# A change to a kernel

A Trainium2 kernel in Tile. Each change is traced through the code before it is run; then its result is given, and at the end why.

## The inputs

From the reference program:

~~~python
D_MODEL = 1024
BATCH = 1
SEQ = 256
DEPTH = 2
GRID_W = 64
NA_HEADS = 8
NA_HEAD_DIM = 64
NA_WIN_R = 8
NA_WIN_C = 16
NA_W = NA_HEADS * NA_HEAD_DIM
MLA_HEADS = 4
MLA_Q_RANK = 384
MLA_KV_RANK = 256
MLA_NOPE = 128
MLA_ROPE = 64
MLA_V = 128
MLA_QK = MLA_NOPE + MLA_ROPE
MLA_W = MLA_HEADS * MLA_V
GQA_HEADS = 8
GQA_KV_HEADS = 2
GQA_HEAD_DIM = 64
GQA_WINDOW = 128
GQA_Q_W = GQA_HEADS * GQA_HEAD_DIM
GQA_KV_W = GQA_KV_HEADS * GQA_HEAD_DIM
BLOCK = 128
N_BRANCH = 3
D_FF = 2816
CONV_W = 3
ROPE_THETA = 10000.0
EPS = 1e-6
NEG_INF = -1e30
IN_SPLITS = (3 * NA_W, MLA_Q_RANK, MLA_KV_RANK, MLA_ROPE, GQA_Q_W, 2 * GQA_KV_W, N_BRANCH * D_MODEL)
IN_W = 3 * NA_W + MLA_Q_RANK + MLA_KV_RANK + MLA_ROPE + GQA_Q_W + 2 * GQA_KV_W + N_BRANCH * D_MODEL
DEEPNORM_ALPHA = (2 * DEPTH) ** 0.25
DEEPNORM_BETA = (8 * DEPTH) ** -0.25
LN_EPS = 1e-5
ROPE_THETA_2 = 500000.0
ROPE_FRACTION = 4
RWKV_HEAD_DIM = 64
RWKV_DIM = D_MODEL // 2
RWKV_HEADS = RWKV_DIM // RWKV_HEAD_DIM
def setup_inputs(seed=0):
    out = dict(first_inputs(seed))
    for name, value in second_inputs(seed + 1).items():
        if name != "x":
            out[name + "_2"] = value
    return out
def setup_inputs(seed=0):
    import zlib
    import numpy as np
    out = dict(_drawn_inputs(seed))
    spreads = {}
    factors = {'b_gate': 8.0,
     'na_rpb': 3.345,
     'mla_qa_g': 8.0,
     'mla_kva_g': 6.646,
     'gqa_sink': 8.0,
     'ab_w_up_2': 8.0,
     'ab_a0_2': 8.0,
     'ab_k_k_2': 59.435,
     'ab_k_a_2': 23.604,
     'ab_lnx_g_2': 28.43,
     'ab_lnx_b_2': 26.437}
    for name, (base, spread) in spreads.items():
        noise = np.random.default_rng([zlib.crc32(name.encode()), seed]).standard_normal(out[name].shape)
        drawn = base * np.exp(spread * noise) if base else spread * noise
        out[name] = __import__('jax').numpy.asarray(drawn.astype(out[name].dtype))
    for name, factor in factors.items():
        out[name] = (out[name] * factor).astype(out[name].dtype)
    return out
~~~

## The kernel

This version passes the check below. Parts that the changes do not touch are left out, as marked.

~~~python
import itertools
import math
from contextlib import ExitStack
import numpy as np
import concourse.bass as bass
import concourse.tile as tile
from concourse import mybir
from concourse._compat import with_exitstack
F32 = mybir.dt.float32
F32R = mybir.dt.float32r
AF = mybir.ActivationFunctionType
OP = mybir.AluOpType
AX = mybir.AxisListType
PSUM = bass.MemoryType.PSUM
P = 128
T = 256
D = 1024
KT = D // P
NEG = -1e30
D_FF = 2816
IN_W = 6080
ALPHA = 4.0 ** 0.25
DECAY = math.exp(-0.5)
C_NAQ, C_NAK, C_NAV = 0, 512, 1024
C_CQ, C_KR = 1536, 2176
C_GQ, C_GKV, C_GATE = 2240, 2752, 3008
R_COLS = 1824
def _layout(parts):
    at, out = 0, {}
    for name, width in parts:
        out[name] = (at, width)
        at += width
    return out, at
CA, CA_W = _layout([("ident", 128), ("cos", 256), ("sin", 256), ("colmask", 64), ("band", 512)])
CB, CB_W = _layout([
# ... lines 36 to 39 left out
CB_RWKV, CB_DIL = CB["dil"][0], CB["cos2"][0]
def _const_a():
    a = np.zeros((P, CA_W), np.float32)
    def put(name, x):
        at, w = CA[name]
        a[:x.shape[0], at:at + w] = x.reshape(x.shape[0], w)
# ... lines 46 to 61 left out
def _const_b():
    a = np.zeros((P, CB_W), np.float32)
    f = np.float32
    def put(name, x):
        at, w = CB[name]
        a[:x.shape[0], at:at + w] = np.asarray(x, f).reshape(x.shape[0], w)
    def both(fn):
        q0 = np.arange(P)[:, None]
        m = [fn(q0, np.arange(P)[None, :]), fn(q0 + P, np.arange(T)[None, :])]
        return np.where(np.concatenate(m, 1), 0.0, NEG).astype(f)
    put("causal", both(lambda i, j: j <= i))
    put("dil", np.concatenate([
        both(lambda i, j: (j <= i) & (i - j <= 128)),
        both(lambda i, j: (j <= i) & ((i - j) % 4 == 0) & (i - j <= 512)),
        both(lambda i, j: (j <= i) & ((i - j) % 16 == 0) & (i - j <= 2048)),
    ], 1))
    s = np.arange(P)[:, None]
# ... lines 79 to 83 left out
    incl = u[:, None] <= u[None, :]
    two = lambda m: np.concatenate([m, m], 0)
    put("strict", -np.kron(np.eye(2), strict))
    put("incl", two(incl))
    def level(b):
        r, c = u[:, None], u[None, :]
        return (r // (2 * b) == c // (2 * b)) & (r % (2 * b) >= b) & (c % (2 * b) < b)
    put("levels", np.concatenate([np.kron(np.eye(2), level(b) + np.eye(64)) for b in (8, 16, 32)], 1))
    at = u[:, None] // 8 == u[None, :] // 8
    put("near", -two(strict & at).astype(f))
    put("eye8", np.arange(P)[:, None] % 8 == np.arange(8)[None, :])
    put("ones8", s // 8 == t // 8)
    half = 16
    inv = (f(500000.0) ** (-np.arange(half, dtype=f) / f(half))).astype(f)
    ang = np.arange(T, dtype=f)[:, None] * inv[None, :]
    cos, sin = np.cos(ang).astype(f).T, np.sin(ang).astype(f).T
    put("cos2", np.concatenate([cos, cos]))
    put("sin2", np.concatenate([-sin, sin]))
    return a
def _f(ap):
    return ap.bitcast(F32)
class Weights:
    def __init__(self, kt, n, parts):
        self.kt, self.n, self.parts = kt, n, parts
    def at(self, i, k, cols):
        return self.parts[k // self.n][i][:, k % self.n, cols]
class Core:
    def __init__(self, ctx, tc):
        self.tc, self.nc = tc, tc.nc
        e = ctx.enter_context
        self.cst = e(tc.tile_pool(name="cst", bufs=1))
        self.wp = e(tc.tile_pool(name="wp", bufs=3))
        self.act = e(tc.tile_pool(name="act", bufs=1))
        self.ps = e(tc.tile_pool(name="ps", bufs=1, space=PSUM))
        self.n_w = 0
    def lin(self, shape=(P, 2, T)):
        return self.ps.tile(list(shape), F32, name="lin", tag="lin", bufs=3)
    def bank(self, tag, shape, bufs=2):
        return self.ps.tile(list(shape), F32, name=tag, tag=tag, bufs=bufs)
    def weights(self, kt, cols, srcs):
        nc = self.nc
        raw = self.wp.tile([P, kt, cols], F32, name="raw", tag="raw", bufs=2)
        for dst, src in srcs:
            nc.sync.dma_start(dst(raw), src)
        n = max(1, 1024 // cols)
        parts = []
        for k0 in range(0, kt, n):
            m = min(n, kt - k0)
            src = raw[:, k0:k0 + m, :]
            hi = self.wp.tile([P, m, cols], F32R, name="whi", tag="whi", bufs=4)
            lo = self.wp.tile([P, m, cols], F32R, name="wlo", tag="wlo", bufs=4)
            nc.scalar.copy(hi, src)
            c = cols * m // 4 // 128 * 128
            s_, h_, l_ = (t.rearrange("p k c -> p (k c)") for t in (src, _f(hi), lo))
            if c:
                nc.gpsimd.tensor_tensor(l_[:, :c], s_[:, :c], h_[:, :c], op=OP.subtract)
            nc.vector.tensor_tensor(l_[:, c:], s_[:, c:], h_[:, c:], op=OP.subtract)
            parts.append((hi, lo))
        return Weights(kt, n, parts)
    def wcols(self, w, k0, kt, c0, cols):
        src = w[k0 * P:(k0 + kt) * P, c0:c0 + cols].rearrange("(k p) n -> p k n", p=P)
        return self.weights(kt, cols, [(lambda r: r, src)])
    def mm3(self, out, w, k, cols, x, xs, first, last, w_moves=False):
        for j, (a, b) in enumerate(((0, 0), (0, 1), (1, 0))):
            a_, b_ = w.at(a, k, cols), x[b][xs]
            if w_moves:
                a_, b_ = b_, a_
            self.nc.tensor.matmul(out, a_, b_, start=first and j == 0, stop=last and j == 2)
    def feat(self, out, w, col, x, k0=0, m=P):
        for k in range(w.kt):
            self.mm3(out, w, k, slice(col, col + m), x, (slice(None), k0 + k, slice(None)), k == 0, k == w.kt - 1)
    def tok(self, out, w, col, cols, x, t, k0=0, first=True, last=True):
        for k in range(w.kt):
            self.mm3(out, w, k, slice(col, col + cols), x, (slice(None), k0 + k, slice(t * P, (t + 1) * P)),
                     first and k == 0, last and k == w.kt - 1, True)
    def both(self, w, x):
        out = [self.bank("lin", (P, T), 3) for _ in range(2)]
        for k in range(w.kt):
            for f in range(2):
                self.mm3(out[f], w, k, slice(f * P, (f + 1) * P), x, (slice(None), k, slice(None)),
                         k == 0, k == w.kt - 1)
        return out
    def split(self, hi, lo, src):
        self.nc.scalar.copy(hi, src)
        self.nc.vector.tensor_tensor(lo, src, _f(hi), op=OP.subtract)
    def split_scaled(self, hi, lo, src, scale):
        nc = self.nc
        nc.scalar.activation(hi, src, AF.Copy, scale=scale)
        nc.vector.scalar_tensor_tensor(lo, src, scale, _f(hi), op0=OP.mult, op1=OP.subtract)
    def token_sums(self, tiles, w=1, sel=None):
        nc = self.nc
        p = self.bank("tr", (P, 2, w))
        sel = self.ones[:, 0:w] if sel is None else sel
        for t in range(2):
            for i, a in enumerate(tiles):
                nc.tensor.matmul(p[:, t, :], a[:, t * P:(t + 1) * P], sel, start=i == 0, stop=i == len(tiles) - 1)
        return p
    def rsqrt(self, sums, n, eps, w=1):
        nc = self.nc
        v = self.act.tile([P, 2, w], F32, name="var", tag="var", bufs=4)
        r = self.act.tile([P, 2, w], F32, name="rnat", tag="rnat", bufs=4)
        nc.vector.tensor_scalar(v, sums, 1.0 / n, eps, op0=OP.mult, op1=OP.add)
        nc.gpsimd.tensor_tensor(r, v, self.mhalf[:, None, 0:w].to_broadcast([P, 2, w]), op=OP.pow)
        return r
    def rows(self, c, name):
        nc = self.nc
        p = self.bank("tr", (P, T))
        for t in range(2):
            nc.tensor.transpose(p[:, t * P:(t + 1) * P], c[:, t, 0:1].to_broadcast([P, P]), self.ident)
        r = self.act.tile([P, T], F32, name=name, tag="rstd", bufs=3)
        nc.scalar.copy(r, p)
        return r
def bc(ap, n):
    return ap[:, None, :].to_broadcast([ap.shape[0], n, ap.shape[1]])
def back(ap):
    dims = [list(d) for d in ap.ap]
    step, n = dims[-1]
    return bass.AP(tensor=ap.tensor, offset=ap.offset + step * (n - 1), ap=dims[:-1] + [[-step, n]])
def cols_of(j):
    return slice(256 * j, 256 * j + 256)
def transpose(k, x, j):
    p = k.bank("tr", (P, 2, T))
    for t in range(2):
        for f in range(2):
            c = (2 * j + f) * P
            k.nc.tensor.transpose(p[:, f, t * P:(t + 1) * P], x[:, t, c:c + P], k.ident)
    return p
class Rms:
    def __init__(self, k, x, g):
        self.k, self.x, self.g = k, x, g
        self.hi = k.act.tile([P, KT, T], F32R, name="hh", tag="hh")
        self.lo = k.act.tile([P, KT, T], F32R, name="hl", tag="hl")
        self.ssq = k.act.tile([P, 2, 4], F32, name="ssq", tag="ssq", bufs=2)
    def feed(self, t, c, part=None):
        k, nc, x = self.k, self.k.nc, self.x
        j = c.start // 256
        xs = x[:, t, c]
        if part is not None:
            nc.vector.tensor_tensor(xs, part, xs, op=OP.add)
        sq = k.act.tile([P, 256], F32, name="sq", tag="sq", bufs=2)
        nc.scalar.activation(sq, xs, AF.Square, accum_out=self.ssq[:, t, j:j + 1])
        if t == 0:
            return
        p = transpose(k, x, j)
        for f in range(2):
            t = 2 * j + f
            k.split_scaled(self.hi[:, t, :], self.lo[:, t, :], p[:, f, :], self.g[:, t:t + 1])
    def end(self, eps=1e-6):
        k = self.k
        s = k.act.tile([P, 2, 1], F32, name="sums", tag="var", bufs=4)
        k.nc.vector.tensor_reduce(s, self.ssq[:, :, None, :], axis=AX.X, op=OP.add)
        self.rn = k.rsqrt(s, D, eps)
        self.r = k.rows(self.rn, "r")
        return self.r
def load_x(k, x):
    xt = k.act.tile([P, 2, D], F32, name="x", tag="x")
    for t in range(2):
        k.nc.sync.dma_start(xt[:, t, :], x[0, t * P:(t + 1) * P, :])
    return xt
def spread(k, v, b):
    k.nc.scalar.dma_start(b, bass.AP(tensor=v.tensor, offset=v.offset, ap=[[0, P], [1, D]]))
    return b
def columns(k, rows, name):
    nc = k.nc
    n = sum(r.shape[0] for r in rows)
    assert n <= P
    cols = k.cst.tile([P, n], F32, name=name)
    nat = k.act.tile([P, P], F32, name="vn", tag="vn", bufs=2)
    out, at = [], 0
    for r in rows:
        m = r.shape[0]
        nc.scalar.dma_start(nat[at:at + m, :], r)
        out.append(cols[:, at:at + m])
        at += m
    p = k.bank("tr", (P, P))
    nc.tensor.transpose(p[:, :n], nat[:n, :], k.ident[:n, :n])
    nc.vector.tensor_copy(cols, p[:, :n])
    return out
def rows_of(v):
    return v.rearrange("(n p) -> n p", p=P)
class First:
    def __init__(self, k, a):
        self.k, self.a = k, a
        self.cols = [{}, {}]
        self.cols[0]["norm1_g"], = columns(k, [rows_of(a["norm1_g"][0])], "cols0")
    def vectors(self):
        k, a = self.k, self.a
        nc = k.nc
        for l in range(2):
            d = self.cols[l]
            names = ["mla_qa_g", "mla_kva_g", "b_gate", "norm2_g", "conv_b"] + ["norm1_g"] * l
            d.update(zip(names, columns(k, [rows_of(a[n][l]) for n in names], f"cols{l}a")))
            w = columns(k, [rows_of(a["conv_w"][l, i]) for i in range(2)], f"cols{l}b")
            w += columns(k, [rows_of(a["conv_w"][l, 2])], f"cols{l}c")
            d["w0"], d["w1"], d["w2"] = w
            s = k.cst.tile([P, 8], F32, name=f"sink{l}")
            g = a["gqa_sink"]
            nc.scalar.dma_start(s, bass.AP(tensor=g.tensor, offset=g.offset + 8 * l, ap=[[0, P], [1, 8]]))
            ns = k.cst.tile([P, 8], F32, name=f"nsink{l}")
            nc.vector.tensor_scalar(ns, s, -1.0, None, op0=OP.mult)
            d["sink"], d["nsink"] = s, ns
    def evac(self, dst, ps, r, n=2, scale=None):
        nc = self.k.nc
        if scale is None:
            nc.vector.tensor_tensor(dst, ps, bc(r, n), op=OP.mult)
        else:
            nc.vector.scalar_tensor_tensor(dst, ps, scale, bc(r, n), op0=OP.mult, op1=OP.mult)
    def transposed(self, p_, rev=False):
        k, nc = self.k, self.k.nc
        tr = k.bank("tr", (P, 2, 2, P))
        for qt in range(2):
            for kt in range(2):
                nc.tensor.transpose(tr[:, kt, qt, :], p_[:, qt, kt * P:(kt + 1) * P], k.ident)
        pt = self.mp.tile([P, 2, 2, P], F32, name="pT", tag="pT", bufs=2)
        if rev:
            nc.scalar.copy(back(pt.rearrange("p k q t -> p k (q t)")), tr.rearrange("p k q t -> p k (q t)"))
        else:
            nc.scalar.copy(pt, tr)
        return pt
    def finish(self, y, wbr_rows=None):
        k, nc = self.k, self.k.nc
        yh = self.mp.tile([P, 4, T], F32R, name="yh", tag="yh", bufs=2)
        yl = self.mp.tile([P, 4, T], F32R, name="yl", tag="yl", bufs=2)
        for qt in range(2):
            tr = k.bank("tr", (P, 4, P))
            for f in range(4):
                nc.tensor.transpose(tr[:, f, :], y[:, qt, f * P:(f + 1) * P], k.ident)
            k.split(yh[:, :, qt * P:(qt + 1) * P], yl[:, :, qt * P:(qt + 1) * P], tr)
        return yh, yl
    def normalise(self, y, pv, qt, h0, n, d, extra=None):
        nc = self.k.nc
        rec = self.mp.tile([P, n], F32, name="rec", tag="rec", bufs=4)
        if extra is None:
            nc.vector.reciprocal(rec, pv[:, :, d])
        else:
            den = self.mp.tile([P, n], F32, name="den", tag="den", bufs=4)
            nc.vector.tensor_tensor(den, pv[:, :, d], extra, op=OP.add)
            nc.vector.reciprocal(rec, den)
        nc.vector.tensor_tensor(
            y[:, qt, h0 * d:(h0 + n) * d].rearrange("p (h d) -> p h d", d=d), pv[:, :, :d],
            rec[:, :, None].to_broadcast([P, n, d]), op=OP.mult)
    def rope(self, i0, n):
        k, nc = self.k, self.k.nc
        rin, sw = self.rin, self.rsw
        for a, b in ((0, 32), (32, 0), (64, 96), (96, 64)):
            nc.sync.dma_start(sw[a:a + 32, i0:i0 + n, :], rin[b:b + 32, i0:i0 + n, :])
        x, s = rin[:, i0:i0 + n, :], sw[:, i0:i0 + n, :]
        nc.gpsimd.tensor_tensor(x, x, bc(k.cos, n), op=OP.mult)
        nc.vector.tensor_tensor(s, s, bc(k.sin, n), op=OP.mult)
        nc.vector.tensor_tensor(x, x, s, op=OP.add)
    def small_rms(self, c, n, w):
        k, nc = self.k, self.k.nc
        sq = self.big((n, T), "csq")
        nc.scalar.activation(sq, c, AF.Square)
        rn = k.rsqrt(k.token_sums([sq[:, i, :] for i in range(n)]), w, 1e-6)
        return k.rows(rn, "rc"), rn
    def mixer(self, l, x, rms, then=None):
        k, nc, a, d = self.k, self.k.nc, self.a, self.cols[l]
        w_in = a["w_in"][l]
        with k.tc.tile_pool(name=f"mix{l}", bufs=1) as mp:
            self.mp = mp
            def big(shape, name, dt=F32):
                return mp.tile([P] + list(shape), dt, name=name, tag="big", bufs=8)
# ... lines 347 to 352 left out
            for i in range(3):
                c0 = C_CQ + 256 * i
                if i < 2:
                    w = k.wcols(w_in, 0, KT, c0, 256)
                else:
                    def src(c, n):
                        return w_in[:, c:c + n].rearrange("(k p) n -> p k n", p=P)
                    w = k.weights(KT, 256, [(lambda t: t[:, :, :192], src(c0, 192)),
                                            (lambda t: t[:, :, 192:], src(C_KR, 64))])
                ps = k.lin()
                k.feat(ps[:, 0, :], w, 0, h)
                k.feat(ps[:, 1, :], w, P, h)
                if r is None:
                    r = rms.end()
                    rn = rms.rn
                    if then:
                        then()
                if i < 2:
                    self.evac(ct[:, 2 * i:2 * i + 2, :], ps, r)
                else:
                    self.evac(ct[:, 4:5, :], ps[:, 0:1, :], r, 1)
                    self.evac(self.rin[:, 2:3, :], ps[:, 1:2, :], r, 1)
            chi = big((5, T), "chi", F32R)
            clo = big((5, T), "clo", F32R)
            for i in range(5):
                g = d["mla_qa_g"][:, i:i + 1] if i < 3 else d["mla_kva_g"][:, i - 3:i - 2]
                k.split_scaled(chi[:, i, :], clo[:, i, :], ct[:, i, :], g)
            rq, _ = self.small_rms(ct[:, 0:3, :], 3, 384)
# ... lines 381 to 385 left out
            vm = mp.tile([P, 2, 4, 129], F32, name="vm")
            nc.gpsimd.memset(vm[:, :, :, 128:129], 1.0)
            cq, ck = (chi[:, 0:3, :], clo[:, 0:3, :]), (chi[:, 3:5, :], clo[:, 3:5, :])
            def heads(src, kt, c0, n):
                return k.weights(kt, 4 * n, [
                    (lambda t, i=i: t[:, i, :].rearrange("p (h c) -> p h c", c=n), src[:, i, :, c0:c0 + n])
                    for i in range(kt)])
            w = heads(wuq, 3, 128, 64)
# ... lines 394 to 416 left out
            for i in range(2):
                srcs = []
                for half in range(2):
                    src = w_in[:, C_GQ + half * 256 + i * 128:C_GQ + half * 256 + i * 128 + 128]
                    srcs.append((half, src))
                w = k.weights(KT, 256, [
                    (lambda t, half=half, j=j: t[:, :, j * 128 + half * 64:j * 128 + half * 64 + 64],
                     src[:, j * 64:(j + 1) * 64].rearrange("(k p) n -> p k n", p=P))
                    for half, src in srcs for j in range(2)])
                ps = k.lin()
                for f in range(2):
# ... lines 428 to 431 left out
            vg = mp.tile([P, 2, 2, 65], F32, name="vg")
            nc.gpsimd.memset(vg[:, :, :, 64:65], 1.0)
            gk = mp.tile([P, 2, P], F32, name="gk")
# ... lines 435 to 445 left out
            y = mp.tile([P, 2, 512], F32, name="y_nat", tag="y_nat", bufs=1)
            sc_ = 192.0 ** -0.5
            for hp in range(2):
                pts = []
                for hh in range(2):
                    hd = 2 * hp + hh
                    rows = slice((hd % 2) * 64, (hd % 2) * 64 + 64)
                    s = k.bank("sc", (P, 2, T))
                    for qt in range(2):
                        q = slice(qt * P, (qt + 1) * P)
                        nc.tensor.matmul(s[:, qt, :], qn[:, hd, q], kn[:, hd, :], start=True, stop=False)
                        nc.tensor.matmul(s[:, qt, :], self.rin[rows, hd // 2, q], self.rin[rows, 2, :],
                                         start=False, stop=True)
                    mx = mp.tile([P, 2], F32, name="mx", tag="mx", bufs=4)
                    nm = mp.tile([P, 2], F32, name="nm", tag="nm", bufs=4)
                    nc.vector.tensor_reduce(mx, s, axis=AX.X, op=OP.max)
                    nc.vector.tensor_scalar(nm, mx, -sc_, None, op0=OP.mult)
                    pr = mp.tile([P, 2, T], F32, name="pr", tag="pr", bufs=3)
# ... lines 464 to 476 left out
            vn = mp.tile([P, 2, 8, 65], F32, name="vn_")
            nc.gpsimd.memset(vn[:, :, :, 64:65], 1.0)
            for dst, c0, sc in ((nq, C_NAQ, 0.125), (nk, C_NAK, None)):
                for j in range(2):
                    w = k.wcols(w_in, 0, KT, c0 + j * 256, 256)
                    ps = k.lin()
                    for f in range(2):
                        k.feat(ps[:, f, :], w, f * P, h)
                    o = dst[:, 2 * j:2 * j + 2, :]
                    self.evac(back(o) if dst is nq else o, ps, r, 2, sc)
            for j in range(2):
                w = k.wcols(w_in, 0, KT, C_NAV + j * 256, 256)
# ... lines 489 to 495 left out
            y = mp.tile([P, 2, 512], F32, name="y_nat", tag="y_nat", bufs=1)
            for kv in range(2):
                rows = slice(kv * 64, kv * 64 + 64)
                nm = mp.tile([P, 2, 4], F32, name="nmg", tag="nmg", bufs=2)
                pvs = None
                pts = []
                for j in range(4):
# ... lines 503 to 507 left out
                    pr = mp.tile([P, 2, T], F32, name="pr", tag="pr", bufs=3)
# ... lines 509 to 515 left out
                    pt = self.transposed(pr)
                    if pvs is None:
                        pvs = [k.bank("pv", (P, 4, 65), 1), k.bank("lin", (P, 4, 65), 3)]
                    for qt in range(2):
# ... lines 520 to 522 left out
                es = mp.tile([P, 2, 4], F32, name="es", tag="es", bufs=2)
# ... lines 524 to 533 left out
            for hg in range(2):
                nab = big((4, 6, 64), "nab")
                for odd in range(2):
                    for j in range(4):
                        src = bass.AP(tensor=rpb.tensor,
                                      offset=rpb.offset + l * 3720 + (hg * 4 + j) * 465 + (4 + odd) * 31 - 48,
                                      ap=[[1, 64], [31, 6], [1, 64]])
                        nc.sync.dma_start(nab[odd * 64:odd * 64 + 64, j, :, :], src)
                nabf = nab.rearrange("p h r c -> p (h r) c")
                nc.gpsimd.tensor_tensor(nabf, nabf, k.colmask[:, None, :].to_broadcast([P, 24, 64]), op=OP.add)
                nabs.append(nab)
            y = mp.tile([P, 2, 512], F32, name="y_nat", tag="y_nat", bufs=1)
            for hg in range(2):
                pvs = None
                for j in range(4):
                    hd = 4 * hg + j
                    rows = slice((hd % 2) * 64, (hd % 2) * 64 + 64)
                    s = k.bank("sc", (P, 2, T))
                    for qt in range(2):
                        nc.tensor.matmul(s[:, qt, :], nq[rows, hd // 2, qt * P:(qt + 1) * P],
                                         nk[rows, hd // 2, :], start=True, stop=True)
                    pr = mp.tile([P, 2, T], F32, name="pr", tag="pr", bufs=3)
                    nm = mp.tile([P, 2], F32, name="nm", tag="nm", bufs=4)
# ... lines 557 to 563 left out
                    pt = self.transposed(pr, True)
                    if pvs is None:
                        pvs = [k.bank("pv", (P, 4, 65), 1), k.bank("lin", (P, 4, 65), 3)]
                    for qt in range(2):
# ... lines 568 to 577 left out
            for j in range(4):
# ... lines 579 to 582 left out
                for t in range(2):
                    nxt.feed(t, cols_of(j), ps[:, t, :])
        return nxt
    def branch(self, l, b, h, r, y, m, first=False, last=False):
# ... lines 587 to 605 left out
        for i in range(2):
            w = k.wcols(w_br, 0, 4, i * 512, 512)
            for j in range(2):
                ps = k.lin()
                for f in range(2):
                    k.feat(ps[:, f, :], w, (2 * j + f) * P, y)
                t = slice(4 * i + 2 * j, 4 * i + 2 * j + 2)
                if first:
                    nc.vector.tensor_tensor(m[:, t, :], ps, g[:, t, :], op=OP.mult)
                else:
                    nc.vector.tensor_tensor(g[:, t, :], ps, g[:, t, :], op=OP.mult)
                    nc.gpsimd.tensor_tensor(m[:, t, :], m[:, t, :], g[:, t, :], op=OP.add)
# ... lines 618 to 621 left out
    def ffn(self, l, x, rms, next_g):
# ... lines 623 to 625 left out
        NF = D_FF // P
        r = None
        with k.tc.tile_pool(name=f"ffn{l}", bufs=1) as fp:
            ah = fp.tile([P, NF, T], F32R, name="ah")
            al = fp.tile([P, NF, T], F32R, name="al")
            us = [fp.tile([P, 2, T + 2], F32, name=f"u{i}") for i in range(4)]
# ... lines 632 to 634 left out
            for j in range(NF // 2):
                cs = []
                for s in range(2):
                    w = k.wcols(w_up, 0, KT, s * D_FF + j * 256, 256)
                    ps = k.lin()
                    for f in range(2):
                        k.feat(ps[:, f, :], w, f * P, h)
                    if r is None:
                        r = rms.end()
                    u = us[(2 * j + s) % 4]
                    self.evac(u[:, :, 1:T + 1], ps, r)
                    c = fp.tile([P, 2, T], F32, name="c", tag="c", bufs=4)
                    for f in range(2):
                        i = s * NF + 2 * j + f
                        nc.scalar.activation(c[:, f, :], u[:, f, 1:T + 1], AF.Identity,
                                             bias=d["conv_b"][:, i:i + 1], scale=d["w1"][:, i:i + 1])
                        nc.vector.scalar_tensor_tensor(c[:, f, :], u[:, f, 0:T], d["w0"][:, i:i + 1], c[:, f, :],
                                                       op0=OP.mult, op1=OP.add)
                        nc.vector.scalar_tensor_tensor(c[:, f, :], u[:, f, 2:T + 2], d["w2"][:, i:i + 1],
                                                       c[:, f, :], op0=OP.mult, op1=OP.add)
                    cs.append(c)
                nc.scalar.activation(cs[1], cs[1], AF.Gelu_apprx_tanh)
                nc.gpsimd.tensor_tensor(cs[0], cs[0], cs[1], op=OP.mult)
                k.split(ah[:, 2 * j:2 * j + 2, :], al[:, 2 * j:2 * j + 2, :], cs[0])
            nxt = Rms(k, x, next_g)
            self.down(k, w_down, NF, (ah, al), nxt.feed)
        return nxt
    @staticmethod
    def down(k, w, nk, act, feed):
        chunks = [(k0, min(8, nk - k0)) for k0 in range(0, nk, 8)]
        for j in range(4):
            ps = [k.bank("sc", (P, 256)), k.bank("lin", (P, 256), 3)]
            ahead = 2 if j == 3 else 1
            groups = [[c] for c in chunks[:-ahead]] + [chunks[-ahead:]]
            for group in groups:
                ws = [k.wcols(w, k0, kt, j * 256, 256) for k0, kt in group]
                for t in range(2):
                    for (k0, kt), wt in zip(group, ws):
                        k.tok(ps[t], wt, 0, 256, act, t, k0, first=k0 == 0, last=k0 + kt == nk)
                    if group is groups[-1]:
                        feed(t, cols_of(j), ps[t])
def setup(k, a):
    nc = k.nc
    ca = k.cst.tile([P, CA_W], F32, name="ca")
    nc.scalar.dma_start(ca[:, 0:P], a["const_a"][:, 0:P])
    k.rest = lambda: nc.scalar.dma_start(ca[:, P:], a["const_a"][:, P:])
    get = lambda n: ca[:, CA[n][0]:CA[n][0] + CA[n][1]]
    k.ident, k.cos, k.sin, k.colmask, k.band = (get(n) for n in ("ident", "cos", "sin", "colmask", "band"))
    k.ones = k.cst.tile([P, P], F32, name="ones")
    nc.gpsimd.memset(k.ones, 1.0)
    k.mhalf = k.cst.tile([P, 8], F32, name="mhalf")
    nc.gpsimd.memset(k.mhalf, -0.5)
class Norm:
    def __init__(self, k, x, g, b, out=None):
        self.k, self.x, self.g, self.b, self.out = k, x, g, b, out
        self.st = [[], []]
        self.alpha = ALPHA
        self.h = None
    def feed(self, t, c, part):
        k, nc = self.k, self.k.nc
        xs = self.x[:, t, c]
        nc.vector.scalar_tensor_tensor(xs, xs, self.alpha, part, op0=OP.mult, op1=OP.add)
        n = c.stop - c.start
        if not self.st[t]:
            self.st[t] = [k.act.tile([P, D // n, 6], F32, name="bst", tag="bst", bufs=2), 0]
        st, i = self.st[t]
        nc.vector.bn_stats(st[:, i, :], xs)
        self.st[t][1] += 1
        if c.stop == D:
            self.end(t)
    def end(self, t):
        k, nc = self.k, self.k.nc
        v = k.act.tile([P, 4], F32, name="mv", tag="mv", bufs=4)
        mu, rn = v[:, 0:1], v[:, 2:3]
        nc.vector.bn_aggr(v[:, 0:2], self.st[t][0])
        nc.vector.tensor_scalar(rn, v[:, 1:2], 1e-5, None, op0=OP.add)
        nc.gpsimd.tensor_tensor(rn, rn, k.mhalf[:, 0:1], op=OP.pow)
        nc.vector.scalar_tensor_tensor(v[:, 3:4], mu, -1.0, rn, op0=OP.mult, op1=OP.mult)
        if self.out is None and self.h is None:
            self.h = [k.act.tile([P, KT, T], F32R, name=n, tag=n) for n in ("hh", "hl")]
        tok = slice(t * P, (t + 1) * P)
        for j in range(4):
            c = cols_of(j)
            xs = self.x[:, t, c]
            if j == 3:
                nc.scalar.activation(xs, xs, AF.Identity, scale=rn, bias=v[:, 3:4])
                nc.gpsimd.tensor_tensor(xs, xs, self.g[:, c], op=OP.mult)
                nc.gpsimd.tensor_tensor(xs, xs, self.b[:, c], op=OP.add)
            else:
                nc.vector.scalar_tensor_tensor(xs, xs, mu, self.g[:, c], op0=OP.subtract, op1=OP.mult)
                nc.vector.scalar_tensor_tensor(xs, xs, rn, self.b[:, c], op0=OP.mult, op1=OP.add)
            if self.out is not None:
                nc.sync.dma_start(self.out[0, tok, c], xs)
                continue
            p = k.bank(("tr", "sc")[j % 2], (P, 2, P))
            for f in range(2):
                nc.tensor.transpose(p[:, f, :], xs[:, f * P:(f + 1) * P], k.ident)
            fs = slice(2 * j, 2 * j + 2)
            k.split(self.h[0][:, fs, tok], self.h[1][:, fs, tok], p)
class Second:
    def __init__(self, k, a):
        self.k, self.a = k, a
        nc = k.nc
        mix = a["ab_shift_mix_2"][0]
        vs = [("mix", mix[:1792].rearrange("(n p) -> n p", p=P)), ("a0", rows_of(a["ab_a0_2"][0])),
              ("kk", rows_of(a["ab_k_k_2"][0])), ("ka", rows_of(a["ab_k_a_2"][0])),
              ("rk", a["ab_r_k_2"][0].rearrange("(n h) d -> n (h d)", h=2)),
              ("lg", rows_of(a["ab_lnx_g_2"][0])), ("lb", rows_of(a["ab_lnx_b_2"][0]))]
        vs.append(("final", rows_of(a["final_g"])))
        self.c = dict(zip([n for n, _ in vs], columns(k, [v for _, v in vs], "cols2")))
        m2 = k.cst.tile([P, 1], F32, name="mix2")
        nc.scalar.dma_start(m2[0:32, :], mix[1792:1824].rearrange("(p o) -> p o", o=1))
        om = k.cst.tile([P, 16], F32, name="om")
        nc.vector.tensor_scalar(om[:, 0:14], self.c["mix"], -1.0, 1.0, op0=OP.mult, op1=OP.add)
        nc.vector.tensor_scalar(om[0:32, 14:15], m2[0:32, :], -1.0, 1.0, op0=OP.mult, op1=OP.add)
        ika = k.cst.tile([P, 4], F32, name="ika")
        nc.vector.tensor_scalar(ika, self.c["ka"], -1.0, 1.0, op0=OP.mult, op1=OP.add)
        self.c["om"], self.c["mix2"], self.c["ika"] = om, m2, ika
    def consts(self, pool, c0, c1):
        k, nc = self.k, self.k.nc
        cb = pool.tile([P, c1 - c0], F32, name="cb")
        nc.scalar.dma_start(cb, self.a["const_b"][:, c0:c1])
        self.b = {n: cb[:, s - c0:s - c0 + w] for n, (s, w) in CB.items() if s >= c0 and s + w <= c1}
    def rotary(self, x, n):
        k, nc = self.k, self.k.nc
        sw = self.mp.tile([32, n, T], F32, name="rsw", tag="rsw", bufs=self.rot_bufs)
        nc.sync.dma_start(sw[0:16], x[16:32, :, :])
        nc.sync.dma_start(sw[16:32], x[0:16, :, :])
        x = x[0:32, :, :]
        nc.gpsimd.tensor_tensor(x, x, bc(self.b["cos2"][0:32], n), op=OP.mult)
        nc.gpsimd.tensor_tensor(sw, sw, bc(self.b["sin2"][0:32], n), op=OP.mult)
        nc.vector.tensor_tensor(x, x, sw, op=OP.add)
    def causal_pv(self, p, pv, v, tag="tr"):
        k, nc = self.k, self.k.nc
        tr = k.bank(tag, (P, 3, P), 3 if tag == "lin" else 2)
        for i in range(3):
            nc.tensor.transpose(tr[:, i, :], p[:, i * P:(i + 1) * P], k.ident)
        pt = self.mp.tile([P, 3, P], F32, name="pT", tag="pT", bufs=2)
        nc.scalar.copy(pt, tr)
        nc.tensor.matmul(pv[0], pt[:, 0, :], v(0), start=True, stop=True)
        for kt in range(2):
            nc.tensor.matmul(pv[1], pt[:, 1 + kt, :], v(kt), start=kt == 0, stop=kt == 1)
    def normalise(self, y, pv):
        nc, n = self.k.nc, y.shape[1]
        rec = self.mp.tile([P, n], F32, name="rec", tag="rec", bufs=4)
        nc.vector.reciprocal(rec, pv[:, :, 128])
        nc.vector.tensor_tensor(y, pv[:, :, :128], rec[:, :, None].to_broadcast([P, n, 128]), op=OP.mult)
    def to_feat(self, y, yh, yl, n, tag="tr"):
        k, nc = self.k, self.k.nc
        for qt in range(2):
            tr = k.bank(tag, (P, n, P), 3 if tag == "lin" else 2)
            for f in range(n):
                nc.tensor.transpose(tr[:, f, :], y[:, qt, f, :], k.ident)
            k.split(yh[:, :, qt * P:(qt + 1) * P], yl[:, :, qt * P:(qt + 1) * P], tr)
    def rwkv_moba(self, x, rms):
# ... lines 790 to 795 left out
        def r4(name, shape=(4, T), dt=F32):
            return mp.tile([P] + list(shape), dt, name=name, tag="r4", bufs=10)
        wa = r4("wa", (2, 512))
        wup, aup = wa[:, 0, :], wa[:, 1, :]
        nc.sync.dma_start(wup[0:64, :], a["ab_w_up_2"][0])
        nc.sync.dma_start(wup[64:65, :], a["ab_w0_2"][0:1, :])
        nc.sync.dma_start(aup[64:128, :], a["ab_a_up_2"][0])
        zs = [mp.tile([P, 2, T + 1], F32, name=f"z{i}", tag="z", bufs=2) for i in range(2)]
        for z in zs:
            nc.gpsimd.memset(z[:, :, 0:1], 0.0)
        st = {"n": 0, "r": None}
        def project(c0, cols, dsts):
            w = k.wcols(w_in, 0, KT, c0, cols)
            ps = k.lin()
            for f, (dst, m, mix, om) in enumerate(dsts):
                k.feat(ps[0:m, f, :], w, f * P, h, m=m)
            if st["r"] is None:
                st["r"] = rms.end()
            r = st["r"]
# ... lines 815 to 818 left out
            nc.vector.tensor_tensor(z[0:m, 0:n, 1:T + 1], ps[0:m, 0:n, :], bc(r[0:m, :], n), op=OP.mult)
            for f, (dst, m, mix, om) in enumerate(dsts):
                nc.scalar.activation(dst, z[0:m, f, 1:T + 1], AF.Copy, scale=om)
                nc.vector.scalar_tensor_tensor(dst, z[0:m, f, 0:T], mix, dst, op0=OP.mult, op1=OP.add)
        zl = r4("zl")
        col = lambda t, i, m=P: t[0:m, i:i + 1]
        mix, om = c["mix"], c["om"]
        project(1536, 256, [(zl[:, 0, :], P, col(mix, 12), col(om, 12)), (zl[:, 1, :], P, col(mix, 13), col(om, 13))])
        project(1792, 32, [(zl[0:32, 2, :], 32, col(c["mix2"], 0, 32), col(om, 14, 32))])
        def heads(q, name):
            t = r4(name)
            for j in range(2):
                i = 4 * q + 2 * j
                project(i * P, 256, [(t[:, 2 * j + f, :], P, col(mix, i + f), col(om, i + f)) for f in range(2)])
            return t
        K, R = heads(1, "k4"), heads(0, "r4_")
# ... lines 835 to 842 left out
        A = r4("a4")
# ... lines 844 to 856 left out
        for j in range(2):
# ... lines 858 to 865 left out
            nc.scalar.activation(pi[:, 2 * j:2 * j + 2, :], p, AF.Exp, scale=DECAY)
        ch = lambda t: t.rearrange("p f (c t) -> p f c t", t=64)
        sel = b["bones"][:, 0:128:64]
        def head_rows(n, tag="tr"):
# ... lines 870 to 881 left out
        def head_sums(x4):
            p = k.bank("tr", (P, 2, 8))
            for t in range(2):
                for i in range(4):
                    nc.tensor.matmul(p[:, t, 2 * i:2 * i + 2], x4[:, i, t * P:(t + 1) * P], sel, start=True, stop=True)
            return p
        KK = r4("kk")
        for i in range(4):
            nc.scalar.activation(KK[:, i, :], K[:, i, :], AF.Copy, scale=c["kk"][:, i:i + 1])
        sq = r4("kksq")
        nc.scalar.activation(sq, KK, AF.Square)
        p = head_sums(sq)
        n1 = mp.tile([P, 2, 8], F32, name="n1")
        n2 = mp.tile([P, 2, 8], F32, name="n2")
        nc.vector.tensor_scalar(n1, p, 1e-24, None, op0=OP.max)
        nc.gpsimd.tensor_tensor(n2, n1, k.mhalf[:, None, :].to_broadcast([P, 2, 8]), op=OP.pow)
        for j, p in head_rows(n2):
            nc.vector.tensor_tensor(KK[:, 2 * j:2 * j + 2, :], KK[:, 2 * j:2 * j + 2, :], p, op=OP.mult)
        halves = [(slice(hf * 64, hf * 64 + 64),) * 2 for hf in range(2)]
        def r8(name, shape=(4, 4, 128)):
            return mp.tile([P] + list(shape), F32, name=name, tag="r8", bufs=7)
        def by_pair(p, w, v):
            for i in range(4):
                nc.tensor.matmul(p[:, i, :], w(i), v(i), start=True, stop=True)
            return p
        AR = mp.tile([P, 4, 4, 2, 64], F32, name="ar", tag="r8", bufs=7)
        AQ, RQ = AR[:, :, :, 0, :], AR[:, :, :, 1, :]
        nc.vector.tensor_tensor(AQ, ch(KK), pp[:, :, :, 0:64], op=OP.mult)
        AP_ = r4("ap")
        nc.gpsimd.tensor_tensor(AP_, A, pi, op=OP.mult)
        def off_zero(t):
            for rw, hc in halves:
                nc.gpsimd.memset(t[rw, :, :, 64 - hc.start:128 - hc.start], 0.0)
            return t
        def natural(x8, name):
            n = r8(name)
            for i in range(4):
                p = k.bank("tr", (P, 4, P))
                for cc in range(4):
                    nc.tensor.transpose(p[:, cc, :], x8[:, i, cc, :], ident)
                (nc.scalar.copy if i % 2 else nc.vector.tensor_copy)(n[:, i], p)
            return n
        strict = b["strict"].rearrange("p (h s) -> p h s", s=64)
        m64 = lambda m, n: m[:, None, :].to_broadcast([P, n, 64])
        def scores(x8, name, also=None):
            l0, l1 = r8(name), r4(name + "1", (4, 4, 64))
# ... lines 928 to 942 left out
        small = mp.tile([P, 16, 8], F32, name="small", tag="s8", bufs=1)
        def pick(cc, p):
            nc.vector.tensor_tensor(near[:, cc], p, m64(b["near"], 4), op=OP.mult)
            nc.vector.tensor_reduce(small[:, 4 * cc:4 * cc + 4], near[:, cc].rearrange("p f (b t) -> p f t b", t=8),
                                    axis=AX.X, op=OP.add)
        Bb = off_zero(r8("bb"))
        for rw, hc in halves:
            nc.vector.tensor_tensor(Bb[rw, :, :, hc], ch(AP_)[rw], ch(KK)[rw], op=OP.mult)
        nc.gpsimd.tensor_tensor(RQ, ch(R), pp[:, :, :, 1:65], op=OP.mult)
# ... lines 952 to 961 left out
        inv8 = mp.tile([P, 16, 8], F32, name="inv8", tag="s8", bufs=1)
# ... lines 963 to 974 left out
        Kb = off_zero(r8("kb"))
        for rw, hc in halves:
            nc.vector.tensor_tensor(Kb[rw, :, :, hc], ch(K)[rw], ch(pi)[rw], op=OP.mult)
        for i in range(4):
# ... lines 979 to 1003 left out
        V = heads(2, "v4")
        Tm = r8("tm")
        Z = k.act.tile([P, 4, 4, 128], F32, name="zm", tag="hh")
        Tb = r8("tb")
        def by_chunk(tag, w, v, bufs=2):
            p = k.bank(tag, (P, 4, 128), bufs)
            for i in range(4):
                nc.tensor.matmul(p[:, i, :], w[:, i, :], v[:, i, :], start=True, stop=True)
            return p
        def begin(cc):
            blocks = lambda t: t.rearrange("p f (b t) -> p f b t", t=8)
            nc.vector.tensor_tensor(
                blocks(Tb[:, cc]), inv8[:, 4 * cc:4 * cc + 4, None, :].to_broadcast([P, 4, 16, 8]),
                b["ones8"].rearrange("p (b t) -> p b t", t=8)[:, None].to_broadcast([P, 4, 16, 8]), op=OP.mult)
            p = k.bank("tr", (P, 4, 128))
            for i in range(4):
                nc.tensor.transpose(p[:, i, :], Tb[:, cc, i, :], ident)
            nc.scalar.copy(Tm[:, cc], p)
        def step(lv, cc):
            p = by_chunk("lin", LB0[:, cc], Tm[:, cc], 3)
            nc.vector.tensor_tensor(Z[:, cc], p, b["levels"][:, None, lv * 128:(lv + 1) * 128].to_broadcast([P, 4, 128]),
                                    op=OP.mult)
            if lv < 2:
                p = by_chunk("tr", Tb[:, cc], Z[:, cc])
                nc.scalar.copy(Tm[:, cc], p)
            p = by_chunk("sc", Z[:, cc], Tb[:, cc])
            (nc.vector.tensor_copy if cc % 2 else nc.scalar.copy)(Tb[:, cc], p)
        Bn = natural(Bb, "bn8")
        LK0, LK1 = scores(Kb, "lk")
        Kn = natural(Kb, "kn8")
        Vb = off_zero(r8("vb8"))
        for t in range(2):
# ... lines 1036 to 1038 left out
            m = mp.tile([P, 8], F32, name="vm", tag="yv", bufs=4)
            nc.vector.tensor_reduce(m, p.rearrange("p f (h d) -> p (f h) d", d=64), axis=AX.X, op=OP.add)
            nc.vector.tensor_scalar(m, m, 1.0 / 64, None, op0=OP.mult)
            for c2 in range(2):
                src = slice(c2 * 64, c2 * 64 + 64)
                for hf, (rw, hc) in enumerate(halves):
                    nc.vector.tensor_tensor(Vb[rw, 2 * t + c2, :, hc], p[src, :, hc],
                                            m[src, hf::2, None].to_broadcast([64, 4, 64]), op=OP.subtract)
        S0, X0, Y = r8("s0"), r8("x0"), r4("y4", (2, 4, 128))
        for cc in range(4):
            if cc < 3:
                p = by_pair(k.bank("sc", (P, 4, 128)), lambda i: Kn[:, i, cc, :], lambda i: Vb[:, cc, i, :])
                nc.scalar.copy(S0[:, cc], p)
            p = by_pair(k.bank("tr", (P, 4, 128)), lambda i: LK0[:, cc, i, :], lambda i: Vb[:, cc, i, :])
            nc.vector.tensor_copy(X0[:, cc], p)
            if cc % 2 == 0:
                py = k.bank("lin", (P, 4, 128), 3)
            by_pair(py[cc % 2 * 64:cc % 2 * 64 + 64], lambda i: LK1[:, cc, i, :], lambda i: Vb[:, cc, i, :])
            if cc % 2:
                nc.scalar.copy(Y[:, cc // 2], py)
        gup = r4("gup", (2, 512))
        nc.sync.dma_start(gup[:, 0, :], a["ab_g_up_2"][0, 0:128, :])
        nc.sync.dma_start(gup[0:32, 1, :], a["ab_g_up_2"][0, 128:160, :])
        G = r4("g4")
        for j in range(2):
# ... lines 1064 to 1069 left out
        for j in range(2):
            p = k.bank("sc", (P, 2, T))
            t = slice(2 * j, 2 * j + 2)
            nc.tensor.matmul(p, b["bones"], R[:, t, :], start=True, stop=True)
            nc.vector.tensor_tensor(V[:, t, :], V[:, t, :], p, op=OP.mult)
# ... lines 1075 to 1080 left out
        for lv in range(3):
            for cc in range(4):
                step(lv, cc)
        last = lambda rw, n: pp[rw, :, 0:3, 64:65].to_broadcast([n, 4, 3, 64])
        Ab = off_zero(r8("ab8"))
        for rw, hc in halves:
            nc.vector.tensor_tensor(Ab[rw, :, 1:4, hc], AQ[rw, :, 1:4, :], last(rw, 64), op=OP.mult)
        nc.gpsimd.tensor_tensor(RQ[:, :, 1:4, :], RQ[:, :, 1:4, :], last(slice(0, P), P), op=OP.mult)
        def scan(cc, S):
            xs = X0[:, cc]
            if S is not None:
                p = by_pair(k.bank("sc", (P, 4, 128)), lambda i: Ab[:, i, cc, :], lambda i: S[:, i, :])
                nc.vector.tensor_tensor(xs, xs, p, op=OP.subtract)
            p = by_pair(k.bank("sc", (P, 4, 128)), lambda i: Tb[:, cc, i, :], lambda i: xs[:, i, :])
            u = mp.tile([P, 4, 128], F32, name="u_", tag="z", bufs=2)
            nc.vector.tensor_copy(u, p)
            nS = None
            if cc < 3:
                nS = S0[:, cc]
                if S is not None:
                    d = mp.tile([P, 4, 128], F32, name="d_", tag="z", bufs=2)
                    nc.gpsimd.tensor_tensor(d, S, pp[:, :, cc - 1, 64:65].to_broadcast([P, 4, 128]), op=OP.mult)
                    nc.gpsimd.tensor_tensor(nS, nS, d, op=OP.add)
                p = by_pair(k.bank("sc", (P, 4, 128)), lambda i: Bn[:, i, cc, :], lambda i: u[:, i, :])
                nc.vector.tensor_tensor(nS, nS, p, op=OP.add)
            rw = slice(cc % 2 * 64, cc % 2 * 64 + 64)
# ... lines 1107 to 1113 left out
        yh = k.act.tile([P, KT, T], F32R, name="yh", tag="hh")
        yl = k.act.tile([P, KT, T], F32R, name="yl", tag="hl")
        def head_norm(t):
            y = Y[:, t].rearrange("p f (h d) -> p (f h) d", d=64)
            v = mp.tile([P, 8], F32, name="yv", tag="yv", bufs=4)
            e = mp.tile([P, 8, 64], F32, name="ye", tag="ye", bufs=1)
# ... lines 1120 to 1133 left out
        S = None
        for cc in range(4):
            S = scan(cc, S)
# ... lines 1137 to 1141 left out
        for hp in range(2):
            pvs = [k.bank("pv", (P, 2, 129), 1), k.bank("lin", (P, 2, 129), 3)]
            for hh in range(2):
# ... lines 1145 to 1149 left out
                pr = mp.tile([P, 384], F32, name="pr", tag="pr", bufs=2)
                nm = mp.tile([P, 2], F32, name="nm", tag="nm", bufs=4)
# ... lines 1152 to 1169 left out
    def out_part(self, x, w_out, y, norm, k0, kt):
        k, nc = self.k, self.k.nc
        for j in range(4):
            w = k.wcols(w_out, k0, kt, j * 256, 256)
            ps = k.lin()
            for t in range(2):
                k.tok(ps[:, t, :], w, 0, 256, y, t, k0)
            xs = x[:, :, cols_of(j)]
            nc.vector.scalar_tensor_tensor(xs, xs, ALPHA, ps, op0=OP.mult, op1=OP.add)
            yield
        norm.alpha = 1.0
    def out_proj(self, w_out, y, norm, k0, kt):
        k = self.k
        cols = 8 * 256 // kt
        ws = [k.wcols(w_out, k0, kt, c, cols) for c in range(0, D, cols)]
        for t in range(2):
            for c in range(0, D, 512):
                ps = k.lin((P, 512))
                k.tok(ps, ws[c // cols], c % cols, 512, y, t, k0)
                norm.feed(t, slice(c, c + 512), ps)
    def dilated(self, x, h):
# ... lines 1191 to 1194 left out
        yh = mp.tile([P, 8, T], F32R, name="yh")
        yl = mp.tile([P, 8, T], F32R, name="yl")
        sc_ = 128.0 ** -0.5
        def project(hp, got):
            qs = mp.tile([P, 4, 2, T], F32, name="qs", tag="qs", bufs=3)
            vb = mp.tile([P, 2, 2, 129], F32, name="vb", tag="vb", bufs=3)
# ... lines 1201 to 1220 left out
        def attend(hp, qs, vb):
            prs = []
            for hh in range(2):
                pr = mp.tile([P, 3, 384], F32, name="pr", tag="pr", bufs=2)
                nm = mp.tile([P, 2, 3], F32, name="nm", tag="nm", bufs=4)
# ... lines 1226 to 1245 left out
            y = mp.tile([P, 2, 2, 128], F32, name="y", tag="y", bufs=2)
# ... lines 1247 to 1264 left out
    def mlp(self, l, x, h, out=None):
        k, nc, a = self.k, self.k.nc, self.a
        w1, w2 = a["mlp_w1_2"][l], a["mlp_w2_2"][l]
        with k.tc.tile_pool(name=f"mlp{l}", bufs=1) as self.mp:
            mp = self.mp
            norm = self.norm(x, "ln2", l, out)
            ah = mp.tile([P, 32, T], F32R, name="ah")
            al = mp.tile([P, 32, T], F32R, name="al")
            for j in range(16):
                w = k.wcols(w1, 0, KT, j * 256, 256)
                r = mp.tile([P, 2, T], F32, name="r_", tag="r_", bufs=2)
# ... lines 1276 to 1287 left out
    def norm(self, x, name, l, out=None, tile_of=None):
        if tile_of is None:
            def tile_of(n):
                return self.mp.tile([P, D], F32, name=n)
        gb = [spread(self.k, self.a[f"{name}_{n}_2"][l], tile_of(n + "_")) for n in "gb"]
        return Norm(self.k, x, *gb, out)
    def run(self, x, rms, out):
        k = self.k
        with k.tc.tile_pool(name="rwkv", bufs=1) as self.mp:
            self.consts(self.mp, 0, CB_RWKV)
            h = self.rwkv_moba(x, rms).h
        h = self.mlp(0, x, h)
        with k.tc.tile_pool(name="dil", bufs=1) as self.mp:
            self.consts(self.mp, CB_DIL, CB_W)
            h = self.dilated(x, h).h
        self.mlp(1, x, h, out)
# ... lines 1304 to 1313 left out
    def then():
        k.rest()
        f.vectors()
# ... lines 1317 to 1322 left out
_INS = ["x", "norm1_g", "w_in", "b_gate", "na_rpb", "mla_qa_g", "mla_kva_g", "mla_w_uq", "mla_w_ukv", "gqa_sink",
# ... lines 1324 to 1327 left out
def kernel(**inputs):
# ... lines 1329 to 1335 left out
    a = {n[3:]: nc.dram_tensor(n, v.shape, mybir.dt.from_np(v.dtype), kind="ExternalInput").ap()
         for n, v in arrays.items()}
    out = nc.dram_tensor("out_0", (1, T, D), F32, kind="ExternalOutput").ap()
# ... lines 1339 to 1343 left out
~~~

## The check

Each version is built for the chip and then run in the instruction-level simulator with its race detector on. The run must end, and the outputs must be finite and agree with the reference within bounds. A version can fail by a data race, a semaphore race, a deadlock, NaN or inf, wrong values, a read of memory that it has not written, or a refusal by the build. The simulator fills memory that was never written with NaN and refuses most reads of bytes that still belong to an earlier tile. Tile gives a tile its slot at its first write; tiles of one tag take their slots in the order in which the code first writes them, while other ready work may be reordered; a deadlock over slots is found when the kernel is built.

## Change 1, to the kernel above

~~~diff
--- before.py
+++ after.py
@@ -124,7 +124,12 @@
         nc = self.nc
         raw = self.wp.tile([P, kt, cols], F32, name="raw", tag="raw", bufs=2)
         for dst, src in srcs:
-            nc.sync.dma_start(dst(raw), src)
+            if self.n_w:
+                nc.sync.dma_start(dst(raw), src)
+            else:
+                for s in (slice(0, kt // 2), slice(kt // 2, kt)):
+                    nc.sync.dma_start(raw[:, s], src[:, s])
+        self.n_w += 1
         n = max(1, 1024 // cols)
         parts = []
         for k0 in range(0, kt, n):
@@ -221,7 +226,10 @@
         if part is not None:
             nc.vector.tensor_tensor(xs, part, xs, op=OP.add)
         sq = k.act.tile([P, 256], F32, name="sq", tag="sq", bufs=2)
-        nc.scalar.activation(sq, xs, AF.Square, accum_out=self.ssq[:, t, j:j + 1])
+        if part is None:
+            nc.vector.tensor_tensor_reduce(sq, xs, xs, 1.0, 0.0, OP.mult, OP.add, self.ssq[:, t, j:j + 1])
+        else:
+            nc.scalar.activation(sq, xs, AF.Square, accum_out=self.ssq[:, t, j:j + 1])
         if t == 0:
             return
         p = transpose(k, x, j)
@@ -237,8 +245,8 @@
         return self.r
 def load_x(k, x):
     xt = k.act.tile([P, 2, D], F32, name="x", tag="x")
-    for t in range(2):
-        k.nc.sync.dma_start(xt[:, t, :], x[0, t * P:(t + 1) * P, :])
+    for j in range(4):
+        k.nc.sync.dma_start(xt[:, :, cols_of(j)], x[0, :, cols_of(j)].rearrange("(t p) n -> p t n", p=P))
     return xt
 def spread(k, v, b):
     k.nc.scalar.dma_start(b, bass.AP(tensor=v.tensor, offset=v.offset, ap=[[0, P], [1, D]]))
@@ -677,13 +685,15 @@
     nc = k.nc
     ca = k.cst.tile([P, CA_W], F32, name="ca")
     nc.scalar.dma_start(ca[:, 0:P], a["const_a"][:, 0:P])
-    k.rest = lambda: nc.scalar.dma_start(ca[:, P:], a["const_a"][:, P:])
+    k.rest = lambda: nc.sync.dma_start(ca[:, P:], a["const_a"][:, P:])
     get = lambda n: ca[:, CA[n][0]:CA[n][0] + CA[n][1]]
     k.ident, k.cos, k.sin, k.colmask, k.band = (get(n) for n in ("ident", "cos", "sin", "colmask", "band"))
     k.ones = k.cst.tile([P, P], F32, name="ones")
     nc.gpsimd.memset(k.ones, 1.0)
     k.mhalf = k.cst.tile([P, 8], F32, name="mhalf")
     nc.gpsimd.memset(k.mhalf, -0.5)
+    table = k.cst.tile([P, 8], F32, name="table")
+    nc.scalar.activation(table, k.mhalf, AF.Square)
 class Norm:
     def __init__(self, k, x, g, b, out=None):
         self.k, self.x, self.g, self.b, self.out = k, x, g, b, out
~~~

### Trace

1. The diff, hunk by hunk.
 - `Core.weights`: the first call (`self.n_w` equal to 0) loads `raw` in two halves of `kt` on `nc.sync`, bypassing `dst`. Every call increments `n_w`. Tag `raw`, 2 slots.
 - `Rms.feed`: with `part is None`, the square and row sum move from ScalarE to VectorE. Buffers: `sq` (tag `sq`, 2 slots) and one column of `ssq`.
 - `load_x`: two loads by token half become four loads by 256-column block, into `x`.
 - `setup`: `k.rest` moves from the scalar queue to the sync queue, writing `ca[:, P:]`.
 - `setup`: a new constant `table` [128, 8] in `cst`, written by a ScalarE Square of `k.mhalf`.

2. The first `weights` call. The counter exists: `self.n_w = 0` in `Core.__init__`. The increment `self.n_w += 1` stands after the loop over `srcs`, so a first call with several sources would take the split path for each of them and ignore `dst`. Would the first call have several? In `mixer`, the loop `for i in range(3)` at i = 0 takes `w = k.wcols(w_in, 0, KT, c0, 256)`, which passes a single pair `[(lambda r: r, src)]`. There `dst` is the identity, so bypassing it changes nothing. `r is None` is still tested in this loop, which marks it as the first projection of the layer. The multi-source call is i = 2, by which time `n_w` is 2. The lines of `tile_kernel` are partly left out, and no printed call precedes this one.

3. Shapes of the split. `src = w[0:1024, 1536:1792].rearrange("(k p) n -> p k n", p=P)` is [128, 8, 256]; `raw` is [128, 8, 256]. With kt = 8 the slices are 0:4 and 4:8, so `raw[:, 0:4]` and `src[:, 0:4]` are both [128, 4, 256], and likewise the second half. Together they cover all 8 blocks. The readers use n = 1024 // 256 = 4: k0 = 0 reads `raw[:, 0:4, :]`, k0 = 4 reads `raw[:, 4:8, :]`. Each reader meets exactly one of the two DMAs, and Tile derives the waits from tile access history. Partitions stay in dim 0. The slot is taken at the first half's write, and both halves precede the next `raw` tile in code order, so the rotation of 2 slots keeps its order.

4. Later calls. i = 1 and i = 2, and all others, go through `nc.sync.dma_start(dst(raw), src)` exactly as before. `n_w` is a Python integer at trace time, so no run-time control flow arises.

5. The new VectorE instruction: `nc.vector.tensor_tensor_reduce(sq, xs, xs, 1.0, 0.0, OP.mult, OP.add, self.ssq[:, t, j:j + 1])`. Which calls reach it? `part` defaults to `None`; the calls printed in `mixer` (`nxt.feed(t, cols_of(j), ps[:, t, :])`) and in `down` (`feed(t, cols_of(j), ps[t])`) pass a part, so they stay on ScalarE. Only the feeds of the loaded `x` take the new path, at most eight (t, j) pairs per initial pass.
 Values: in0 = in1 = `xs`, product times 1.0, summed over 256 elements starting from 0.0, into a [128, 1] column. That equals the old `AF.Square` with `accum_out`. The first pair writes `ssq[:, 0, 0:1]`, a middle one `ssq[:, 1, 1:2]`, the last `ssq[:, 1, 3:4]`. Each column is written once, so a start of 0.0 loses nothing.
 The positional order reads output, two inputs, scale, initial scalar, two ops, accumulator. The builder's signature is not on the page, so this order cannot be confirmed; the constants 1.0 and 0.0 before two ALU ops do suit a scale and seed.

6. Legality of its operands. All are fp32. `xs`, `sq` and the `ssq` column lie in SBUF, and all start at partition 0. Could the two SBUF inputs raise the hang between Vector instructions? The Trainium skill's Vector engine page makes that depend on two SBUF inputs starting in different quadrants; the same AP twice starts in the same one. The cost is the shared port pair against GpSimd, which delays and does not corrupt. PSUM is not touched. Low-precision accumulation does not apply to an fp32 sum.

7. Consumers of `ssq`. `end` reads all of it with `tensor_reduce(s, self.ssq[:, :, None, :], axis=AX.X, op=OP.add)` on VectorE. A same-engine read straight after a write is unsafe without a semaphore by that page's DRAIN warning; Tile generates the semaphores from tracked RAW dependencies, and the accumulator AP is an operand of the instruction. Eight columns must be written for the sum: that is settled by the caller, unchanged in count by this hunk. Tag `sq` now has VectorE writers first and ScalarE writers later; nothing in the printed code reads `sq`, so the two slots release after their writes and no circular wait forms.

8. `load_x`. `x[0, :, cols_of(j)]` is [256, 256]; the rearrange with p = 128 gives [128, 2, 256], element (p, t, n) = x[t·128 + p, 256j + n]. The destination `xt[:, :, 256j:256j+256]` is [128, 2, 256]. For j = 0 columns 0:256, j = 1 columns 256:512, j = 2 columns 512:768, j = 3 columns 768:1024: the union is all 1024 columns of both halves. Token t·128 + p lands at partition p, slot t, as in the old loop. The SBUF side steps partitions in dim 0 only and the last dim is contiguous, 1 KiB runs, so the DMA page's warning on later-dim partition steps is not met. `feed(t, c)` reads `x[:, t, c]` of one j; `transpose(k, x, j)` reads both t of the same j, all within one DMA's region, which Tile orders.

9. `k.rest` on the sync queue. It writes `ca[:, 128:]`, while the earlier scalar DMA writes `ca[:, 0:128]`: disjoint bytes, each ordered against its own readers. The readers of `cos`, `sin`, `colmask` and `band` must come after the call in code. `then()` calls `k.rest()` at i = 0 of the first loop, before `self.evac` of that trip; `rope`, the `colmask` add and later users are all further down. Does the move make a cycle? At that point the sync queue holds the loads of `x` and of `raw` for i = 0; the next `raw` loads follow it. The `rest` DMA needs no slot and waits for no reader of those columns, since none exists yet. So it cannot block the `raw` loads behind it for ever.

10. `table`. `cst` has `bufs=1`, and the tile has its own name and thus its own tag: nothing shares its slot. `nc.scalar.activation(table, k.mhalf, AF.Square)` reads all 8 columns of `mhalf`, which `nc.gpsimd.memset(k.mhalf, -0.5)` on the line above wrote; Tile places the cross-engine wait. The result 0.25 is finite and never read. Size is 32 bytes of data per partition; the whole SBUF total cannot be formed from the printed lines, and the growth is small.

11. Weighing. Split loads, column loads and the moved constant all cover the same bytes, with readers placed after writers. The riskiest new access is the accumulator write into `ssq`, closed by one write per (t, j) column, a 0.0 seed and the tracked read in `end`. A refusal over the unseen argument order is the residue. The forecast is that the version will pass.

Verdict before the run: it passes the check (chance of passing: 85 in 100).

### Result

The version passed the check.

## Why change 1 passed

A near version read memory that it had not written, or went out of bounds:

~~~text
RuntimeError: Attempt to read data for sbuf tensor raw_452 (id: 74) accessed memory that's potentially conflicting with
  - raw_277 (line 125, id: 52)
~~~

From that version to this one:

~~~diff
--- before.py
+++ after.py
@@ -125,7 +125,9 @@
         raw = self.wp.tile([P, kt, cols], F32, name="raw", tag="raw", bufs=2)
         for dst, src in srcs:
-            halves = [slice(0, kt)] if self.n_w else [slice(0, kt // 2), slice(kt // 2, kt)]
-            for s in halves:
-                nc.sync.dma_start(dst(raw)[:, s], src[:, s])
+            if self.n_w:
+                nc.sync.dma_start(dst(raw), src)
+            else:
+                for s in (slice(0, kt // 2), slice(kt // 2, kt)):
+                    nc.sync.dma_start(raw[:, s], src[:, s])
         self.n_w += 1
         n = max(1, 1024 // cols)
@@ -684,5 +686,5 @@
     ca = k.cst.tile([P, CA_W], F32, name="ca")
     nc.scalar.dma_start(ca[:, 0:P], a["const_a"][:, 0:P])
-    k.rest = lambda: nc.scalar.dma_start(ca[:, P:], a["const_a"][:, P:])
+    k.rest = lambda: nc.sync.dma_start(ca[:, P:], a["const_a"][:, P:])
     get = lambda n: ca[:, CA[n][0]:CA[n][0] + CA[n][1]]
     k.ident, k.cos, k.sin, k.colmask, k.band = (get(n) for n in ("ident", "cos", "sin", "colmask", "band"))
~~~

The easiest place to break is the load of `raw`, because `dst` may return a view whose dim 1 is not the `kt` axis. In `heads(wuq, 3, 128, 64)` each `dst` is `t[:, i, :].rearrange("p (h c) -> p h c", c=n)`, so dim 1 counts the 4 heads while `kt` is 3.

The near version cut every load with `dst(raw)[:, s]` and `src[:, s]`, where `s` was `slice(0, kt)` after the first call. There `slice(0, 3)` keeps heads 0 to 2, and 64 columns of each of the 3 blocks are never loaded. The split then reads all of `raw`, and those bytes still belong to an earlier tile of the tag. That matches "raw_452" conflicting with "raw_277". The message names neither the call nor the missing columns, so `wuq` is the likely call, not a certain one.

In this version `if self.n_w:` sends every later call through `nc.sync.dma_start(dst(raw), src)`, whole and uncut. Only the first call is cut, on `raw` itself. The first printed one has an identity `dst`, kt = 8, and halves 0:4 and 4:8 that cover the tile. The rule comes from the code and from the checker's refusal to read bytes of an earlier tile.

On a chip. No chip run of this version is shown, and a pass in the simulator leaves that open.

The trace in hindsight. The forecast was right. Steps 2 to 4 decided it: the one-source first call has an identity `dst`, its halves cover all 8 blocks, and later calls use the whole load. 

Step 5 left the argument order of `tensor_tensor_reduce` open, and the pass settles that the build accepts it and the values agree. Step 10 could not form the SBUF total, and the pass settles that the kernel fits. Step 2 rested on the left-out part of `tile_kernel` for which call comes first; the pass is consistent with it. The trace did not examine how dim 1 differs between `dst` views, which is what the near version met.

To carry over. When a shared loader begins to slice its transfers, check for every caller's destination view that the sliced dim has the extent the slice assumes. Here dim 1 was `kt` in one caller and the head count in another.
